# A change to a kernel

A Trainium2 kernel in Tile. Each change is traced through the code before it is run; then its result is given, and at the end why.

## The inputs

From the reference program:

~~~python
D_MODEL = 1024
BATCH = 1
SEQ = 512
DEPTH = 2
GRID_W = 64
CTX_LEN = 256
N_MIXERS = 2
N_MOD = 9
D_FF = 2816
GMLP_D_FF = 6 * D_MODEL
GMLP_HALF = GMLP_D_FF // 2
CHUNK = 128
GMLP_GROUPS = 8
HEAD_DIM = 128
N_HEADS = D_MODEL // HEAD_DIM
N_KV_HEADS = 2
Q_DIM = N_HEADS * HEAD_DIM
KV_DIM = N_KV_HEADS * HEAD_DIM
ROPE_THETA = 10000.0
Q_BLOCK = 128
LN_EPS = 1e-5
RMS_EPS = 1e-6
ALPHA = (2.0 * DEPTH) ** 0.25
BETA = (8.0 * DEPTH) ** -0.25
N_A = (DEPTH + 1) // 2
N_B = DEPTH // 2
kernel_name = "hybrid_gmlp_gqa_macaron_deepnorm_dit"
_drawn_inputs = setup_inputs
def setup_inputs(seed: int = 0) -> dict:
    key = jax.random.key(seed)
    ks = jax.random.split(key, 20)
    f32 = jnp.float32
    nrm = lambda k, shape, s: jax.random.normal(k, shape, f32) * s
    return {
        "x": nrm(ks[0], (BATCH, SEQ, D_MODEL), 1.0),
        "c": nrm(ks[1], (BATCH, D_MODEL), 1.0),
        "ctx": nrm(ks[2], (BATCH, CTX_LEN, D_MODEL), 1.0),
        "c_ctx": nrm(ks[3], (D_MODEL,), 1.0),
        "w_mod": nrm(ks[4], (DEPTH, D_MODEL, N_MOD * D_MODEL), D_MODEL ** -0.5),
        "b_mod": nrm(ks[5], (DEPTH, N_MOD * D_MODEL), 0.02),
        "ln_g": 1.0 + nrm(ks[6], (DEPTH, 3, D_MODEL), 0.02),
        "ln_b": nrm(ks[7], (DEPTH, 3, D_MODEL), 0.02),
        "ffn_w_in": nrm(ks[8], (DEPTH, 2, D_MODEL, 2 * D_FF), D_MODEL ** -0.5),
        "ffn_w_out": nrm(ks[9], (DEPTH, 2, D_FF, D_MODEL), BETA * D_FF ** -0.5),
        "gmlp_w_in": nrm(ks[10], (N_A, D_MODEL, GMLP_D_FF), D_MODEL ** -0.5),
        "gmlp_ln_g": 1.0 + nrm(ks[11], (N_A, GMLP_HALF), 0.02),
        "gmlp_ln_b": nrm(ks[12], (N_A, GMLP_HALF), 0.02),
        "gmlp_w_s": nrm(ks[13], (N_A, GMLP_GROUPS, CHUNK, CHUNK), CHUNK ** -0.5),
        "gmlp_b_s": 1.0 + nrm(ks[14], (N_A, GMLP_GROUPS, CHUNK), 0.02),
        "gmlp_w_out": nrm(ks[15], (N_A, GMLP_HALF, D_MODEL), BETA * GMLP_HALF ** -0.5),
        "attn_w_qkv": nrm(ks[16], (N_B, D_MODEL, Q_DIM + 2 * KV_DIM), D_MODEL ** -0.5),
        "attn_q_norm": 1.0 + nrm(ks[17], (N_B, HEAD_DIM), 0.02),
        "attn_k_norm": 1.0 + nrm(ks[18], (N_B, HEAD_DIM), 0.02),
        "attn_w_o": nrm(ks[19], (N_B, Q_DIM, D_MODEL), BETA * Q_DIM ** -0.5),
    }
def setup_inputs(seed=0):
    import zlib
    import numpy as np
    out = dict(_drawn_inputs(seed))
    spreads = {}
    factors = {'ctx': 6.167,
     'b_mod': 3.42,
     'gmlp_ln_g': 8.0,
     'gmlp_ln_b': 8.0,
     'gmlp_b_s': 8.0,
     'attn_q_norm': 8.0,
     'attn_k_norm': 8.0}
    for name, (base, spread) in spreads.items():
        noise = np.random.default_rng([zlib.crc32(name.encode()), seed]).standard_normal(out[name].shape)
        drawn = base * np.exp(spread * noise) if base else spread * noise
        out[name] = __import__('jax').numpy.asarray(drawn.astype(out[name].dtype))
    for name, factor in factors.items():
        out[name] = (out[name] * factor).astype(out[name].dtype)
    return out
~~~

## The kernel

This version passes the check below. Parts that the changes do not touch are left out, as marked.

~~~python
# ... lines 1 to 7 stand in the diff
AF = mybir.ActivationFunctionType
ALU = mybir.AluOpType
AX = mybir.AxisListType
P = 128
D = 1024
KD = D // P
LAT = 512
CTX = 256
NB_LAT = LAT // P
NB_CTX = CTX // P
NB = NB_LAT + NB_CTX
TOK = LAT + CTX
DEPTH = 2
N_MOD = 9
D_FF = 2816
GMLP_HALF = 3072
GMLP_CH = GMLP_HALF // P
GMLP_GROUPS = 8
HEAD_DIM = 128
N_HEADS = 8
N_KV = 2
GRID_W = 64
ALPHA = (2.0 * DEPTH) ** 0.25
LN_EPS = 1e-5
Z_EPS = LN_EPS / ALPHA**2
RMS_EPS = 1e-6
FF = D_FF // P
W_BUFS = 8
RAW_BUFS = 6
# ... lines 37 to 42 stand in the diff
OPENED = 6
KEPT, READ_BACK = 4, 10
KEPT_LAT, READ_BACK_LAT = 12, 9
AHEAD = 3
CLOSE, CLOSE_LAT = 6, 8
HALF = 3
HT = HALF * P
MOD_PLAN = [
    [(0, 2), (0, 3), (0, 4)],
    [(0, 5), (0, 6), (0, 7), (0, 8), (1, 0), (1, 1)],
    [(1, 5), (1, 2), (1, 3)],
    [(1, 6), (1, 4), (1, 7)],
    [],
    [(1, 8)],
]
class Pinned:
    def __init__(self, tc, engine):
        self.tc, self.engine = tc, engine
    def __getattr__(self, name):
        f = getattr(self.engine, name)
        def call(*args, **kwargs):
            return self.tc.keep_in_program_order(f(*args, **kwargs))
        return call
class Backbone:
    def __init__(self, tc, io):
        self.tc, self.nc, self.io = tc, tc.nc, io
        nc = tc.nc
        self.pe, self.dve, self.act = Pinned(tc, nc.tensor), nc.vector, nc.scalar
        self.sp, self.pool = Pinned(tc, nc.sync), Pinned(tc, nc.gpsimd)
    def run(self):
        tc = self.tc
        with (
            tc.tile_pool(name="const", bufs=1) as self.const,
            tc.tile_pool(name="main", bufs=1) as self.main,
            tc.tile_pool(name="small", bufs=2) as self.small,
            tc.tile_pool(name="dram", bufs=1, space=bass.MemoryType.DRAM) as self.dram,
        ):
            with ExitStack() as self.psum_stack:
                self.psum_layout(0)
                self.body()
    def psum_layout(self, pairs):
        self.psum_stack.close()
        pool = self.tc.tile_pool(name=f"psum{pairs}", bufs=8 - 2 * pairs, space=bass.MemoryType.PSUM)
        self.psum, self.pairs = self.psum_stack.enter_context(pool), pairs
    def bank(self):
        return self.psum.tile([P, 512], F32, tag="ps", name="ps")
    def pair(self):
        return self.psum.tile([P, 1024], F32, tag="pp", bufs=self.pairs, name="pp")
    def box(self, name, dt=F32R):
        return self.main.tile([P, 3072], dt, tag="box", bufs=9, name=name)
    def q(self, *shape):
        return self.main.tile([P, *shape], F32, tag="q", bufs=6, name="q")
    def sm(self, shape, name, bufs=4, dt=F32):
        if shape == [P]:
            name, bufs = "s512", 3
        return self.small.tile([P, *shape], dt, tag=name, name=name, bufs=bufs)
    def mm(self, out, lhsT, rhs, start, stop, **kw):
        self.pe.matmul(out, lhsT, rhs, start=start, stop=stop, **kw)
    def tp(self, out, in_):
        n = in_.shape[0]
        self.pe.transpose(out, in_, self.ident[0:n, 0:n])
    def split(self, hi, lo, src):
        i = self.act.copy(hi, src)
        self.dve.tensor_tensor(lo, src, hi.bitcast(F32), ALU.subtract)
        return i.ins
    def split_later(self, hi, lo, src, key=None):
        self.act.copy(hi, src)
        self.lows.append((key, lambda: self.dve.tensor_tensor(lo, src, hi.bitcast(F32), ALU.subtract)))
# ... lines 111 to 114 left out
    def slot(self, post, n=1, fills=0):
# ... lines 116 to 124 left out
    def rstd(self, var, n, mul=None, eps=LN_EPS):
        ve = self.sm([n], f"ve{n}")
        rs = self.sm([n], f"rs{n}", 8 if n == 4 else 4)
        if mul is None:
            self.dve.tensor_scalar(ve, var, eps, None, ALU.add)
        else:
            self.dve.tensor_scalar(ve, var, mul, eps, ALU.mult, ALU.add)
        self.last_rstd = self.nc.gpsimd.tensor_tensor(rs, ve, self.mhalf[:, 0:1].to_broadcast([P, n]), ALU.pow).ins
        return rs
    def weight_order(self):
        io = self.io
        jobs = []
        def ffn(l, s, strassen=True, kernel_start=False):
# ... lines 138 to 142 left out
            if strassen:
                jobs.append(("u", [cut(0, f, half) for f, half in start]))
            for f in range(FF):
                if strassen:
                    srcs = [cut(0, f, 0), cut(D_FF, f, 0), cut(D_FF, f, 1), cut(0, f, 1)]
                    jobs.append(("r" if f < OPENED else "s", srcs))
                else:
                    jobs.append(("u", [cut(o, f, half) for o in (0, D_FF) for half in range(2)]))
# ... lines 151 to 158 left out
        def out(wo, order, n):
            for x in range(0, len(order), n):
                jobs.append(("u", [piece(wo, f, half) for half in range(2) for f in order[x : x + n]]))
        def through(wo, n):
            for half, order in enumerate(Acts.orders(n, KEPT, READ_BACK)):
                jobs.append(("u", [piece(wo, f, half) for f in order]))
        wm = io["w_mod"][0].rearrange("(k p) f -> p k f", p=P)
        quarter = lambda q: [
            wm[:, 2 * j : 2 * j + 2, i * D + q * 256 : i * D + q * 256 + 256] for i in (1, 0) for j in range(4)
# ... lines 168 to 173 left out
        for cc in range(GMLP_HALF // 512):
            o = GMLP_HALF + cc * 512
            jobs.append(("u", [wi[k * P : k * P + P, o : o + 512] for k in range(KD)]))
        wi = wi.rearrange("(k p) f -> p k f", p=P)
        us = lambda j: [wi[:, 4 * half : 4 * half + 4, j * P : j * P + P] for half in range(2)]
        for j in range(GMLP_CH):
            jobs.append(("u", us(j)))
# ... lines 181 to 184 left out
        for o in (1024, 0, 512):
            jobs.append(("u", [wq[k * P : k * P + P, o : o + 512] for k in range(KD)]))
# ... lines 187 to 189 left out
        self.wsrc = [s for _, srcs in jobs for s in srcs]
        self.wraw, self.wready, self.wlive, self.raw_live, self.reserve = [], [], 0, 0, 0
        self.unit = self.units(jobs)
    def load_raw(self):
        while self.raw_live < RAW_BUFS and self.wsrc:
            src = self.wsrc.pop(0)
            raw = self.main.tile([P, 512], F32, tag="raw", bufs=RAW_BUFS, name="raw")
            dst = raw if len(src.shape) == 2 else raw[:, :].rearrange("p (a b) -> p a b", b=src.shape[2])
            self.sp.dma_start(dst, src)
            self.wraw.append(raw)
# ... lines 200 to 208 left out
    def unit_of(self, src):
        w = self.main.tile([P, 2, 512], F32R, tag="w", bufs=W_BUFS, name="w")
        self.split_later(w[:, 0], w[:, 1], src, w)
# ... lines 212 to 214 left out
    def units(self, jobs):
        dve = self.dve
        for kind, srcs in jobs:
            if kind == "u":
                for _ in srcs:
# ... lines 220 to 222 left out
                continue
            g1 = self.take()
            if kind == "s":
                yield self.unit_of(g1)
            u1, u2 = self.take(), self.take()
            s1, s2 = self.sums(), self.sums()
            dve.tensor_tensor(s1, u1, u2, ALU.add)
            dve.tensor_tensor(s2, s1, g1, ALU.subtract)
            yield self.unit_of(s2)
            dve.tensor_tensor(u1, g1, u1, ALU.subtract)
            w = self.unit_of(u1)
            self.drop(2)
            yield w
            yield self.unit_of(s1)
            g2 = self.take()
            if kind == "s":
                yield self.unit_of(g2)
            w = self.unit_of(u2)
            self.drop(1)
            yield w
            dve.tensor_tensor(s2, g2, s2, ALU.subtract)
            w = self.unit_of(s2)
            self.drop(1)
            yield w
    def pump(self, most=9):
        while self.wlive + self.reserve < W_BUFS and most:
            w = next(self.unit, None)
            if w is None:
                return
            self.wready.append(w)
            self.wlive += 1
            most -= 1
    def weights(self, n):
        while len(self.wready) < n:
            assert self.wlive + self.reserve < W_BUFS
            self.pump(1)
        out, self.wready = self.wready[:n], self.wready[n:]
        if any(key is w for key, _ in self.lows for w in out):
            self.flush()
        return out
    def release(self, n):
        self.wlive -= n
    def filler_raw(self):
        while len(self.mraw) < MRAW_BUFS and self.mseq:
            raw = self.main.tile([P, 512], F32, tag="mraw", bufs=MRAW_BUFS, name="mraw")
            self.sp.dma_start(raw, self.mseq.pop(0))
            self.mraw.append(raw)
    def next_raw(self):
        self.filler_raw()
        return self.mraw.pop(0)
    def zplace(self):
        return self.main.tile([P, 512], F32, tag="zraw", bufs=ZRAW_BUFS, name="zraw")
# ... lines 275 to 285 stand in the diff
                raw, dve = self.next_raw(), self.dve
                for c in range(nconds):
                    cs = self.cs[:, c * KD + k : c * KD + k + 1]
                    if k:
                        dve.scalar_tensor_tensor(accs[c], raw, cs, accs[c], ALU.mult, ALU.add)
                    else:
                        dve.tensor_scalar(accs[c], raw, cs, None, ALU.mult)
# ... lines 293 to 318 stand in the diff
        self.pending.append([n, f])
    def residual(self, prev, nblocks):
        for b in range(nblocks):
            self.sp.dma_start(self.z[b], self.zsrc[b])
        if prev is None:
            return
        for half in range(2):
            s = slice(half * 512, half * 512 + 512)
            rows = []
            for name in ("ln_g", "ln_b"):
                row = self.zplace()
                src = self.io[name][prev[0], prev[1], s].unsqueeze(0)
                self.sp.dma_start(row, src.to_broadcast([P, 512]))
                rows.append(row)
            for _ in range(1 if half else 3):
                yield
            for b in range(nblocks):
                z = self.z[b][:, s]
                self.dve.tensor_tensor(z, z, rows[0], ALU.mult)
                self.dve.tensor_tensor(z, z, rows[1], ALU.add)
                yield
    def residual_begin(self, prev, nblocks):
        self.zsum = [self.dram.tile([P, D], F32, name=f"zsum{b}") for b in range(nblocks)]
        self.z_begun = {(b, half) for b in range(nblocks) for half in range(2)}
        bias = self.io["ln_b"][prev[0], prev[1]].unsqueeze(0).to_broadcast([P, D])
        for b in range(nblocks):
            self.pool.dma_start(self.zsum[b], bias)
        self.zgain = [self.acc(), self.acc()]
        for half, gain in enumerate(self.zgain):
            src = self.io["ln_g"][prev[0], prev[1], half * 512 : half * 512 + 512]
            self.sp.dma_start(gain, src.unsqueeze(0).to_broadcast([P, 512]))
        self.zseq = [(b, half) for half in range(2) for b in range(nblocks)]
        self.zraw = []
        self.z_raw()
    def z_raw(self):
        while len(self.zraw) < ZRAW_BUFS - 1 and self.zseq:
            b, half = self.zseq.pop(0)
            raw = self.zplace()
            self.sp.dma_start(raw, self.zsrc[b][:, half * 512 : half * 512 + 512])
            self.zraw.append((b, half, raw))
    def residual_step(self):
        if self.zraw:
            b, half, raw = self.zraw.pop(0)
            self.z_raw()
            self.dve.tensor_tensor(raw, raw, self.zgain[half], ALU.mult)
            self.add_to_z(b, half, raw)
    def add_to_z(self, b, half, src):
        s = slice(half * 512, half * 512 + 512)
        op = ALU.add if (b, half) in self.z_begun else ALU.bypass
        self.z_begun.add((b, half))
        self.nc.gpsimd.dma_start(self.zsum[b][:, s], src, accum_op=op)
    def begin_sublayer(self, n):
        mods = [self.mod_unit(*m) for m in MOD_PLAN[n]]
        self.mseq += [
            self.io["w_mod"][l, k * P : k * P + P, i * D + half * 512 : i * D + half * 512 + 512]
            for l, i in MOD_PLAN[n]
            for half in range(2)
            for k in range(KD)
        ]
        if n == 0:
            mods.insert(0, self.vectors_rest())
        self.filler = (s for u in mods for s in u)
    def fill(self, n=1):
        for _ in range(n):
            with self.behind():
                for x in self.pending:
                    x[0] -= 1
                due = [x for x in self.pending if x[0] < 0]
                self.pending = [x for x in self.pending if x[0] >= 0]
                for _, f in due:
                    f()
                next(self.filler, None)
    @contextmanager
    def behind(self):
        with ExitStack() as stack:
            for i in (self.last_rstd, self.last_low):
                if i is not None:
                    stack.enter_context(self.tc.issue_after(i))
            yield
    def need(self, *units):
        for u in units:
            while u not in self.mod_done:
                self.fill()
    def load_gate(self, l, i, nblocks):
# ... lines 403 to 409 stand in the diff
        A = self.sm([2, KD], "modA", 2)
        B = self.sm([2, KD], "modB", 2)
        shift = self.modT[l][:, 0:nconds, i * KD : (i + 1) * KD]
        scale = self.modT[l][:, 0:nconds, (i + 1) * KD : (i + 2) * KD]
        a, b = A[:, 0:nconds], B[:, 0:nconds]
        dve.tensor_scalar(a, scale, 1.0, None, ALU.add)
        r = prev * KD
        bT = self.lnT[:, 1, r : r + KD].unsqueeze(1).to_broadcast([P, nconds, KD])
        gT = self.lnT[:, 0, r : r + KD].unsqueeze(1).to_broadcast([P, nconds, KD])
        dve.tensor_tensor(b, a, bT, ALU.mult)
        dve.tensor_tensor(b, b, shift, ALU.add)
        dve.tensor_tensor(a, a, gT, ALU.mult)
        self.A, self.B = A, B
    def new_h(self, kind, ntok=TOK):
        self.kind = kind
        if kind == "s":
            self.comb, self.made = {}, {"B11", "B21"}
            for name in ("B11", "B21"):
                self.new_comb(name)
            self.h32 = self.box("h32", F32)[:, :].rearrange("p (x k t) -> p x k t", x=2, k=4)
        else:
            self.h = [
                [self.box("h")[:, 0 : 4 * ntok].rearrange("p (k t) -> p k t", k=4) for _ in range(2)]
                for _ in range(2)
            ]
    def new_comb(self, name):
        self.comb[name] = self.box("comb")[:, :].rearrange("p (x k t) -> p x k t", x=2, k=4)
    def h_part(self, b, half):
        s = slice(b * P, b * P + P)
        if self.kind == "s":
            c = self.comb["B21" if half else "B11"]
            return c[:, 0, :, s], c[:, 1, :, s]
        return self.h[0][half][:, :, s], self.h[1][half][:, :, s]
    def hk(self, x, k):
        return self.h[x][k // 4][:, k % 4]
    def h_transposes(self, b, half):
        ps = self.bank()
        for kk in range(4):
            k = half * 4 + kk
            self.tp(ps[:, kk * P : kk * P + P], self.z[b][:, k * P : k * P + P])
        return ps
    def h_affine(self, b, half, ps, on_dve, h32):
        c = 0 if b < NB_LAT else 1
        for kk in range(4):
            k = half * 4 + kk
            s = slice(kk * P, kk * P + P)
            sc, bi = self.A[:, c, k : k + 1], self.B[:, c, k : k + 1]
            if on_dve:
                self.dve.tensor_scalar(h32[:, kk], ps[:, s], sc, bi, ALU.mult, ALU.add)
            else:
                self.act.activation(h32[:, kk], ps[:, s], AF.Identity, bias=bi, scale=sc)
    def h_modulate(self, *parts):
        out = []
        for b, half, ps, on_dve in parts:
# ... lines 464 to 468 left out
            out.append((*self.h_part(b, half), h32))
        lows = []
        for hi, lo, src in out:
            self.act.copy(hi, src)
            lows.append(
                lambda hi=hi, lo=lo, src=src: self.dve.tensor_tensor(lo, src, hi.bitcast(F32), ALU.subtract)
# ... lines 475 to 480 left out
    def combine(self):
        sub = lambda out, a, b: self.dve.tensor_tensor(out, a, b, ALU.subtract)
        cut = lambda t: t[:, :].rearrange("p (k t) -> p k t", t=P)
        at = lambda n: slice(n * P, n * P + P)
        part = lambda name, x, n: self.comb[name][:, x, :, at(n)]
        high = lambda name, n, src: self.act.copy(part(name, 0, n), src)
        def low(name, n, src):
            sub(part(name, 1, n), src, part(name, 0, n).bitcast(F32))
            if n == HALF - 1:
                self.made.add(name)
        h1, h2, t1, t4 = [], [], [], []
        for n in range(HALF):
            b = HALF + n
            banks = [self.h_transposes(b, half) for half in range(2)]
            h1.append(cut(self.z[b][:, 0:512]))
            h2.append(cut(self.z[b][:, 512:1024]))
# ... lines 497 to 501 left out
            t1.append(cut(self.zplace()))
# ... lines 503 to 507 left out
            t4.append(cut(self.main.tile([P, 512], F32, tag="mraw", bufs=MRAW_BUFS, name="t4")))
# ... lines 509 to 547 left out
    def norm_stats(self, st):
        mv = self.sm([2], "mv")
        self.dve.bn_aggr(mv, st)
        return mv, self.rstd(mv[:, 1:2], 1, eps=Z_EPS)
    def norm_bias(self, mv, rs):
        nb = self.sm([1], "nb")
        self.dve.scalar_tensor_tensor(nb, mv[:, 0:1], -1.0, rs, ALU.mult, ALU.mult)
        return nb
    def products(self, ps, b, acts, ws, first=True, last=True):
# ... lines 557 to 563 left out
    def gated(self, b, half, ps, factor, tmp=None):
        s = slice(half * 512, half * 512 + 512)
# ... lines 566 to 568 left out
        self.dve.scalar_tensor_tensor(tmp, ps, factor / ALPHA, self.gate[:, c, s], ALU.mult, ALU.mult)
        return tmp
    def accumulate(self, b, half, acts, ws, factor):
        ps = self.bank()
        self.products(ps, b, acts, ws)
        self.add_to_z(b, half, self.gated(b, half, ps, factor))
    def add_gated(self, b, half, ps, factor, st):
        z = self.z[b][:, half * 512 : half * 512 + 512]
        self.dve.tensor_tensor(z, z, self.gated(b, half, ps, factor), ALU.add)
# ... lines 578 to 580 left out
        for half in range(2):
            self.products(banks[half], b, acts, ws[half * n : half * n + n], first)
        return [lambda half=half: self.add_gated(b, half, banks[half], factor, st) for half in range(2)]
    def stats(self, nblocks):
        st = self.sm([NB, 2, 6], "st", 1)
        return [st[:, b] for b in range(nblocks)]
    def out_proj(self, acts, l, i, factor, end, prev, gate_at=2):
# ... lines 588 to 595 left out
        for half, order in enumerate(orders):
            body = n - CLOSE * half
            for x in range(body):
                f = order[x]
                (w,) = self.weights(1)
                for b in range(NB):
                    if not x:
                        if half:
                            z = self.z[b][:, 0:512]
                            adds.append((b, z, self.gated(b, 0, banks[b], factor)))
                        banks[b] = self.bank()
# ... lines 607 to 618 left out
                if adds and x:
                    b, z, tmp = adds.pop(0)
                    self.dve.tensor_tensor(z, z, tmp, ALU.add)
# ... lines 622 to 642 left out
    def out_proj_latent(self, acts, l, i, factor, end, prev):
# ... lines 644 to 649 left out
        for x in range(n - CLOSE_LAT):
            ws = self.weights(2)
            for b in range(NB_LAT):
                for half in range(2):
                    if not x:
                        banks[b, half] = self.bank()
# ... lines 656 to 700 left out
    def product(self, ps, name, go_on=False):
# ... lines 702 to 705 left out
        for k in range(4):
            s = slice(k * P, k * P + P)
# ... lines 708 to 712 left out
    def part_bank(self):
        return self.bank()[:, 0:HT]
# ... lines 715 to 726 left out
    def new_pieces(self, f):
        if f in (0, 2):
            if f == 2:
                t = self.main.tile([P, 4, HT], F32, tag="gate", bufs=1, name="pieces")
# ... lines 731 to 733 left out
        elif f == 4:
            self.pieces += [self.q(512)[:, 0:HT] for _ in range(2)]
        elif f == 5:
# ... lines 737 to 740 left out
        for f, half in seq:
            self.slot(self.open_half(f, half), 1)
            self.release(1)
    def tile_strassen(self, place, opened, fills):
        act, dve = self.act, self.dve
        T1, T2 = slice(0, HT), slice(HT, TOK)
        temp = lambda: self.q(512)[:, 0:HT]
        def step(ps, name, post, go_on=False, fills=0):
# ... lines 749 to 751 left out
        add = lambda out, a, b: dve.tensor_tensor(out, a, b, ALU.add)
# ... lines 753 to 758 left out
        step(b2, "T2", lambda: add(v, v, b2))
        w = temp()
        step(b4, "T3", lambda: add(w, v, b4), fills=fills)
        step(b3, "T1", lambda: add(w, w, b3))
# ... lines 763 to 770 left out
        def first():
            add(c, v, b4)
# ... lines 773 to 776 left out
        def second():
            add(v, v, b3)
# ... lines 779 to 796 left out
        self.slots = on
        self.dve = Pinned(self.tc, self.nc.vector) if on else self.nc.vector
        self.act = Pinned(self.tc, self.nc.scalar) if on else self.nc.scalar
    def in_proj(self, out, ws, cols, first=True, last=True):
        for x, w in enumerate(ws):
            for kk in range(4):
                k = 4 * x + kk
                s = slice(kk * P, kk * P + P)
                self.mm(out, w[:, 0, s], self.hk(0, k)[:, cols], k == 0, False)
                self.mm(out, w[:, 0, s], self.hk(1, k)[:, cols], False, False)
                self.mm(out, w[:, 1, s], self.hk(0, k)[:, cols], False, k == KD - 1)
    def opening_latent(self):
        ws = [self.weights(4) for _ in range(2)]
        banks = [[self.bank(), self.bank()] for _ in range(2)]
        early, late = slice(0, 2 * P), slice(2 * P, LAT)
# ... lines 812 to 825 left out
    def ffn_latent(self, l, i, nblocks, end, prev):
        acts = Acts(self, FF, LAT, KEPT_LAT, READ_BACK_LAT, f"act{l}{i}_")
        cols = slice(0, LAT)
# ... lines 829 to 844 left out
        for f in range(f, FF):
            pg, pu = self.bank(), self.bank()
# ... lines 847 to 858 left out
    def token_proj(self, blocks, evacuate, fills=1, between=None):
        banks = {}
        def part(w, k, b):
            s = slice(b * P, b * P + P)
# ... lines 863 to 865 left out
            self.mm(banks[b], hl, w[:, 0], False, k == KD - 1)
        if self.hooks:
            groups = [blocks[:2], blocks[2:4], blocks[4:]]
        elif between is not None:
# ... lines 870 to 873 left out
        if len(groups) > 1:
            ws = self.weights(KD)
        for group in groups:
            for b in group:
                banks[b] = self.bank()
            for k in range(KD):
                w = ws[k] if len(groups) > 1 else self.weights(1)[0]
                for b in group:
                    part(w, k, b)
                    if k == KD - 1:
# ... lines 884 to 887 left out
                if group is groups[-1]:
                    self.release(1)
                    if k < KD - 1:
# ... lines 891 to 894 left out
    def gmlp(self, l, i, nblocks, end, prev):
        nc, io, dve, act = self.nc, self.io, self.dve, self.act
        CC = GMLP_HALF // 512
        spill = [self.dram.tile([TOK, 512], F32, name=f"v_spill{cc}") for cc in range(CC)]
        vst = [self.const.tile([P, CC, 6], F32, name=f"vst{b}") for b in range(NB)]
        vbox = self.box("v", F32)
        bias = vbox[:, 3 * TOK : 3 * TOK + 4 * P].rearrange("p (n t) -> p n t", n=4)
        vbox = vbox[:, 0 : 3 * TOK].rearrange("p (n b t) -> p n b t", n=3, b=NB)
        ws_raw = {}
        def load_ws(g):
            if g < GMLP_GROUPS:
                wg = ws_raw[g] = self.sm([P], "w_s")
                self.sp.dma_start(wg, io["gmlp_w_s"][0, g])
        def group(g):
            bs, r = bias[:, g % 2], bias[:, 2 + g % 2]
            self.sp.dma_start(bs, io["gmlp_b_s"][0, g].unsqueeze(0).to_broadcast([P, P]))
            yield
            ps = self.bank()
            self.tp(ps[:, 0:P], ws_raw.pop(g))
# ... lines 914 to 916 left out
            ps = self.bank()
            self.mm(ps[:, 0 : 2 * P], self.ones, wT, True, True)
            dve.tensor_copy(r, ps[:, 0:P])
            dve.tensor_tensor(r, r, ps[:, P : 2 * P], ALU.add)
            yield wT, r, bs
        for cc in range(CC):
# ... lines 923 to 929 left out
            if cc == CC - 1:
# ... lines 931 to 933 left out
                self.later(4, lambda: next(following))
# ... lines 935 to 943 left out
        def fetch(j):
            if j < GMLP_CH:
                vr = vbox[:, j % 3]
                src = spill[j // 4][:, (j % 4) * P : (j % 4) * P + P].rearrange("(b p) c -> p b c", p=P)
                self.sp.dma_start(vr, src)
                vraw.append((j, vr))
        def normed(on_act=NB):
            j, vr = vraw.pop(0)
            for b in range(NB):
                n, r = nb[:, b : b + 1], rs[:, b : b + 1]
                if b < on_act:
                    act.activation(vr[:, b], vr[:, b], AF.Identity, bias=n, scale=r)
                else:
                    dve.tensor_scalar(vr[:, b], vr[:, b], r, n, ALU.mult, ALU.add)
# ... lines 958 to 964 left out
        for b in range(NB):
            mv = self.sm([2], "mv")
# ... lines 967 to 972 left out
        def spatial(vn, wT):
            mix = []
            for bb in range(NB // 2):
                ps = self.bank()
# ... lines 977 to 981 left out
                mix.append(ps)
            return mix
        def project():
            ws = self.weights(2)
            banks = [self.part_bank(), self.part_bank()]
            for x, ps in enumerate(banks):
                self.in_proj(ps, ws, slice(x * HT, x * HT + HT))
# ... lines 989 to 991 left out
        for j in range(GMLP_CH):
# ... lines 993 to 1005 left out
            if j and j + 1 < GMLP_CH:
                us.append(project())
# ... lines 1008 to 1010 left out
            base = self.sm([P], "base", 2)
            dve.scalar_tensor_tensor(base, r, self.sguT[:, GMLP_CH + j : GMLP_CH + j + 1], bs, ALU.mult, ALU.add)
# ... lines 1013 to 1015 left out
            base3 = base[:, :].unsqueeze(1).to_broadcast([P, 2, P])
            for step in range(2):
                for bb in range(NB // 2):
                    ph = mix[bb][:, :].rearrange("p (b s t) -> p b s t", s=2, t=P)
                    so = S3[:, 2 * bb : 2 * bb + 2]
                    dve.scalar_tensor_tensor(
                        so, ph[:, :, step], gain, so if step else base3, ALU.mult, ALU.add
                    )
            if j + 1 < GMLP_CH:
                vns.append(normed(NB if j else 3))
            for x, ps in enumerate(banks):
                cols = slice(x * HT, x * HT + HT)
# ... lines 1028 to 1036 left out
    def rms(self, x, nh):
        sq = self.q(512)[:, 0 : nh * P]
        self.act.activation(sq, x, AF.Square)
        ss = self.sm([nh], f"ss{nh}")
        self.dve.tensor_reduce(ss, sq.rearrange("p (h d) -> p h d", d=P), AX.X, ALU.add)
        return self.rstd(ss, nh, mul=1.0 / HEAD_DIM, eps=RMS_EPS)
    def rope(self, x, b):
        dve = self.dve
        t = self.rope_t[:, b].unsqueeze(1).to_broadcast([P, N_KV, 2, 64])
        w = self.q(2, N_KV, 2, 64)
        x1, x2 = x[:, :, 0:64], x[:, :, 64:128]
        for n, y in enumerate((x1, x2)):
            dve.tensor_tensor(w[:, n], y.unsqueeze(2).to_broadcast([P, N_KV, 2, 64]), t, ALU.mult)
        dve.tensor_tensor(x1, w[:, 0, :, 0], w[:, 1, :, 1], ALU.subtract)
        dve.tensor_tensor(x2, w[:, 0, :, 1], w[:, 1, :, 0], ALU.add)
    def rope_tables(self):
        self.rope_q = []
        for n in range(2):
            t = self.main.tile([P, NB_LAT, 2, 64], F32, tag="sums", bufs=2, name="rope_q")
            g = self.qk_gain[:, 0, n * 64 : n * 64 + 64].unsqueeze(1).to_broadcast([P, NB_LAT, 64])
            for x in range(2):
                self.dve.tensor_tensor(t[:, :, x], self.rope_t[:, :, x], g, ALU.mult)
            self.rope_q.append(t)
    def rope_gain(self, x, b):
# ... lines 1061 to 1063 left out
        for n, y in enumerate((x1, x2)):
            t = self.rope_q[n][:, b].unsqueeze(1).to_broadcast([P, 4, 2, 64])
            dve.tensor_tensor(w[n], y.unsqueeze(2).to_broadcast([P, 4, 2, 64]), t, ALU.mult)
        dve.tensor_tensor(x1, w[0][:, :, 0], w[1][:, :, 1], ALU.subtract)
        dve.tensor_tensor(x2, w[0][:, :, 1], w[1][:, :, 0], ALU.add)
    def transposed(self, src, dst):
        n = len(src)
        ps = self.bank()
        for x in range(n):
            self.tp(ps[:, x * P : x * P + P], src[x])
        view = ps[:, 0 : n * P].rearrange("p (n t) -> p n t", t=P)
        return lambda: self.split(dst[0], dst[1], view)
    def attention(self, l, i, nblocks, end, prev):
        nc, io, dve, act = self.nc, self.io, self.dve, self.act
# ... lines 1078 to 1088 left out
        self.sp.dma_start(self.rope_t, io["rope"].rearrange("(b p) s f -> p b s f", p=P))
# ... lines 1090 to 1111 left out
        def new_qT(half, p):
            box = self.box("qT")
            qT[half, p] = box[:, 0:2048].rearrange("p (x h t) -> p x h t", x=2, h=4)
            boxes.append(box)
            o_t[len(boxes) - 1] = box[:, 2048:3072].rearrange("p (x t) -> p x t", x=2)
        def q_transposed(half, b):
            o = slice((b % 2) * P, (b % 2) * P + P)
            dst = [qT[half, b // 2][:, x, :, o] for x in range(2)]
            for h in range(4):
                qT_of[4 * half + h, b] = [d[:, h] for d in dst]
            self.transposed([q_tok[half][b][:, h] for h in range(4)], dst)()
# ... lines 1123 to 1138 left out
        def scores(n):
# ... lines 1140 to 1143 left out
            for c in (slice(0, 512), slice(512, TOK)):
# ... lines 1145 to 1147 left out
            nm = self.sm([1], "nm")
            dve.tensor_reduce(nm, sc[:, 0:TOK], AX.X, ALU.max, negate=True)
# ... lines 1150 to 1152 left out
        def softmax(n, sc, nm, rs):
            p = pring[:, (n + 2) % 4]
            su = self.sm([1], "su")
            act.activation(p, sc[:, 0:TOK], AF.Exp, bias=nm, scale=rs, accum_out=su)
# ... lines 1157 to 1163 left out
        def probs(n, p):
            o = slice((n % 2) * P, (n % 2) * P + P)
# ... lines 1166 to 1172 left out
        def values(pr):
            h, b = units[2 * pr]
            v = vv[:, h // 4]
            po = self.bank()[:, 0 : 2 * P]
# ... lines 1177 to 1187 left out
            c = slice(b * P, b * P + 2 * P)
# ... lines 1189 to 1205 left out
        q1 = self.main.tile([P, NB_LAT, 4, P], F32, tag="gate", bufs=1, name="q_tok")
        q_tok.append([q1[:, b] for b in range(NB_LAT)])
# ... lines 1208 to 1226 left out
        for n in range(len(units)):
# ... lines 1228 to 1239 left out
            if n % 2:
                queue.append(values(n // 2))
            if n < 14 and n >= 4 and n % 3 == 1:
                q_transposed(1, n // 3 - 1)
                if n == 13:
                    self.load_gate(l, i + 2, NB_LAT)
            for b in out_at.get(n, ()):
                if b == 0:
                    wo = self.weights(8)
                    acts = outputs(0)
                for half in range(2):
                    self.accumulate(b, half, acts, wo[4 * half : 4 * half + 4], 1.0)
                if b == NB_LAT - 1:
                    self.release(8)
            if n % 2:
                self.pump(2)
            if n >= 2 and n % 3 == 2:
                self.residual_step()
        wo = self.weights(8)
        self.psum_layout(0)
        self.new_z(nblocks)
        for b in range(nblocks):
            self.sp.dma_start(self.z[b], self.zsum[b])
        st = self.stats(nblocks)
        def closing(b):
            if b == 1:
                while queue:
                    step()
            banks = [self.bank(), self.bank()]
            return self.close(b, banks, outputs(1), wo, 1.0, st[b]), st[b]
        end.run(NB_LAT, closing)
        self.release(8)
    def setup(self):
        nc, io, const = self.nc, self.io, self.const
        self.ident = const.tile([P, P], F32, name="ident")
        make_identity(nc, self.ident)
        one = const.tile([P, 1], F32, name="one")
        nc.gpsimd.memset(one, 1.0)
        self.mhalf = const.tile([P, 1], F32, name="mhalf")
        nc.gpsimd.memset(self.mhalf, -0.5)
        self.cs = const.tile([P, 2 * KD], F32, name="cs")
        self.modT = [const.tile([P, 2, N_MOD * KD], F32, name=f"modT{l}") for l in range(DEPTH)]
        self.lnT = const.tile([P, 2, DEPTH * 3 * KD], F32, name="lnT")
        self.sguT = const.tile([P, 2 * GMLP_CH], F32, name="sguT")
        self.qk_gain = const.tile([P, 2, P], F32, name="qk_gain")
        self.ones = const.tile([P, P], F32R, name="ones")
        self.bT = const.tile([P, 2 * KD], F32, name="bT")
        steps = [
            self.columns(self.cs, [io["c"][0], io["c_ctx"]], AF.Silu),
            self.columns(self.bT, [io["b_mod"][0, 0 : 2 * D]]),
        ]
        self.dve.tensor_copy(self.ones, one[:, :].to_broadcast([P, P]))
        for f in steps:
            f()
        self.csr = const.tile([P, KD, 4], F32R, name="csr")
        cs = self.cs[:, :].rearrange("p (c k) -> p k c", k=KD)
        self.last_split = self.split(self.csr[:, :, 0:2], self.csr[:, :, 2:4], cs)
    def columns(self, dst, srcs, func=None):
        rows = self.sm([P], "rows", 2)
        n = 0
        for s in srcs:
            s = s.rearrange("(k p) -> k p", p=P)
            self.sp.dma_start(rows[n : n + s.shape[0], :], s)
            n += s.shape[0]
        def finish():
            ps = self.bank()
            self.tp(ps[:, 0:n], rows[0:n, :])
            if func is None:
                src = ps[:, 0:n]
                if len(dst.shape) == 3:
                    src = src.rearrange("p (a b) -> p a b", a=dst.shape[1])
                self.dve.tensor_copy(dst, src)
            else:
                self.act.activation(dst, ps[:, 0:n], func)
        return finish
    def vectors_rest(self):
        io = self.io
        def read(*args):
            self.later(READ_LATER, self.columns(*args))
        for t, name in enumerate(("ln_g", "ln_b")):
            read(self.lnT[:, t], [io[name].rearrange("l j d -> (l j d)")])
        for t, name in enumerate(("attn_q_norm", "attn_k_norm")):
            self.sp.dma_start(self.qk_gain[:, t], io[name].to_broadcast([P, P]))
        def rest():
            read(self.sguT, [io["gmlp_ln_g"][0], io["gmlp_ln_b"][0]])
            self.dve.tensor_scalar(self.qk_gain[:, 0], self.qk_gain[:, 0], HEAD_DIM ** -0.5, None, ALU.mult)
        self.later(READ_LATER + 1, rest)
        yield
    def start(self):
        io, act, dve = self.io, self.act, self.dve
        Q = D // 4
        self.new_h("s")
        A = self.A = self.sm([2, KD], "modA", 2)
        B = self.B = self.modT[0][:, :, 0:KD]
        self.new_z(NB)
        for q in range(4):
            for b in range(HALF):
                c = slice(q * Q, q * Q + Q)
                self.nc.gpsimd.dma_start(self.z[b][:, c], io["x"][0, b * P : b * P + P, c])
        def gemv(q):
            row = self.bank()
            for n in range(2):
                for j in range(4):
                    (w,) = self.weights(1)
                    w = w[:, :, :].rearrange("p x (a b) -> p x a b", b=Q)
                    for a in range(2):
                        k = 2 * j + a
                        o = row[0:4, n * Q : n * Q + Q]
                        self.mm(o, self.csr[:, k], w[:, 0, a], k == 0, False)
                        self.mm(o, self.csr[:, k], w[:, 1, a], False, k == KD - 1)
                    self.release(1)
                    self.pump(2)
            rs = self.q(512)
            act.copy(rs[0:4, :], row[0:4, :])
            return rs
        def vectors(q, rs):
            ps = self.bank()
            for x in range(4):
                self.tp(ps[:, 4 * x : 4 * x + 4], rs[0:4, x * P : x * P + P])
            ks = slice(2 * q, 2 * q + 2)
            for n, i in enumerate((1, 0)):
                js = slice(i * KD + 2 * q, i * KD + 2 * q + 2)
                m = self.modT[0][:, :, js]
                view = ps[:, 8 * n : 8 * n + 8].rearrange("p (k s c) -> p s c k", s=2, c=2)
                dve.tensor_tensor(m, view[:, 0], self.bT[:, js].unsqueeze(1).to_broadcast([P, 2, 2]), ALU.add)
                dve.tensor_tensor(m, view[:, 1], m, ALU.add)
                if i:
                    dve.tensor_scalar(A[:, :, ks], m, 1.0, None, ALU.add)
        def latent(q):
            banks = [self.bank(), self.bank()]
            for x, ps in enumerate(banks):
                for b in range(HALF):
                    k = 2 * q + x
                    self.tp(ps[:, b * P : b * P + P], self.z[b][:, k * P : k * P + P])
            def finish():
                for x, ps in enumerate(banks):
# ... lines 1376 to 1378 left out
                    if x == 0:
                        act.activation(h32, ps[:, 0:HT], AF.Identity, bias=bi, scale=sc)
                    else:
                        dve.tensor_scalar(h32, ps[:, 0:HT], sc, bi, ALU.mult, ALU.add)
# ... lines 1383 to 1388 left out
        for q in range(4):
# ... lines 1390 to 1393 left out
            if q == 2:
                for b in range(HALF, NB):
                    src = io["x"][0, b * P : b * P + P] if b < NB_LAT else io["ctx"][0, (b - NB_LAT) * P : (b - NB_LAT) * P + P]
                    self.sp.dma_start(self.z[b], src)
# ... lines 1398 to 1403 left out
    def new_z(self, nblocks):
        self.z = []
        for b in range(nblocks):
            if b % HALF == 0:
                box = self.box("z", F32)
            self.z.append(box[:, (b % HALF) * D : (b % HALF) * D + D])
    def body(self):
# ... lines 1411 to 1413 left out
        self.mod_done, self.mod_sent, self.mods, self.zhat = set(), set(), {}, None
        self.last_rstd = self.last_low = None
        self.lows, self.slots, self.filler = [], False, iter(())
# ... lines 1417 to 1429 left out
        for n, (f, l, i, nblocks, _) in enumerate(plan):
# ... lines 1431 to 1434 left out
class Acts:
    def __init__(self, k, n, ntok, keep, back, name):
        self.k, self.n, self.ntok, self.back = k, n, ntok, back
        self.per, self.keep, self.free = 3072 // (2 * ntok), keep, n - keep
        self.dram = [k.dram.tile([P, ntok], F32, name=f"{name}{f}") for f in range(self.free)]
        self.at, self.raw, self.order, self.fresh = {}, {}, Acts.orders(n, keep, back), 0
# ... lines 1441 to 1449 left out
    def place(self, f):
        k = self.k
        if f < self.free:
# ... lines 1453 to 1456 left out
            def done(cols, src):
                if cols.stop == self.ntok:
                    k.pool.dma_start(self.dram[f], to)
# ... lines 1460 to 1464 left out
        return None, lambda cols, src: k.split_later(m[:, 0, cols], m[:, 1, cols], src)
    def feed(self, half, most):
        wanted = self.wanted[half]
        while len(self.raw) < most and wanted:
            f = wanted.pop(0)
            parts = []
            for o in range(0, self.ntok, self.width):
                raw = self.k.q(512)[:, 0 : self.width]
                cols = slice(o, o + self.width)
                self.k.sp.dma_start(raw, self.dram[f][:, cols])
                parts.append((cols, raw))
# ... lines 1476 to 1490 left out
class End:
    def __init__(self, k, n, l, j, nxt):
        self.k, self.n, self.l, self.j, self.nxt = k, n, l, j, nxt
    def begin(self, nblocks):
# ... lines 1495 to 1497 left out
        if self.nxt is None:
            rows = k.box("rows", F32)
            self.g, self.b = rows[:, 0:D], rows[:, D : 2 * D]
            for t, name in ((self.g, "ln_g"), (self.b, "ln_b")):
                k.sp.dma_start(t, k.io[name][self.l, self.j].unsqueeze(0).to_broadcast([P, D]))
# ... lines 1503 to 1507 left out
        k.zhat = [k.dram.tile([P, D], F32, name=f"zhat{self.n}_{b}") for b in range(blocks)]
# ... lines 1509 to 1513 left out
    def inner(self, nblocks, close):
        k = self.k
        lows = []
        for b in range(nblocks):
# ... lines 1518 to 1521 left out
            for add in adds[1:]:
                add()
            mv, rs = k.norm_stats(st)
            final = b == nblocks - 1 and nblocks == NB_LAT
            if 0 < b <= self.early:
                banks = [k.h_transposes(b - 1, half) for half in range(2)]
                if final:
                    parts = [(b - 1, 0, banks[0], False), (b - 1, 1, banks[1], True)]
                    nb = k.norm_bias(mv, rs)
                    k.act.activation(k.z[b], k.z[b], AF.Identity, bias=nb, scale=rs)
# ... lines 1532 to 1539 left out
            if not final:
                k.act.activation(k.z[b], k.z[b], AF.Identity, bias=nb, scale=rs)
# ... lines 1542 to 1548 left out
    def last(self, nblocks, close):
# ... lines 1550 to 1552 left out
        for b in range(nblocks):
            adds, st = close(b)
            for add in adds:
                add()
            mv = k.sm([2], "mv")
# ... lines 1558 to 1561 left out
            if b == nblocks - 1:
                z, mu = k.z[b], mv[:, 0:1]
                for s in (slice(0, 512), slice(512, D)):
                    k.dve.scalar_tensor_tensor(z[:, s], z[:, s], mu, self.g[:, s], ALU.subtract, ALU.mult)
                for s in (slice(0, 512), slice(512, D)):
                    k.dve.scalar_tensor_tensor(z[:, s], z[:, s], rs, self.b[:, s], ALU.mult, ALU.add)
                    k.sp.dma_start(k.io["out"][0, b * P : b * P + P, s], z[:, s])
                break
            nb = k.norm_bias(mv, rs)
            def late(b=b, rs=rs, nb=nb):
                for eng, s in ((k.dve, slice(0, 512)), (k.nc.gpsimd, slice(512, D))):
                    z = k.z[b][:, s]
                    k.act.activation(z, z, AF.Identity, bias=nb, scale=rs)
                    eng.tensor_tensor(z, z, self.g[:, s], ALU.mult)
                    eng.tensor_tensor(z, z, self.b[:, s], ALU.add)
                    k.sp.dma_start(k.io["out"][0, b * P : b * P + P, s], z)
def backbone(tc, io):
    Backbone(tc, io).run()
_INS = [
    "x", "c", "ctx", "c_ctx", "w_mod", "b_mod", "ln_g", "ln_b", "ffn_w_in", "ffn_w_out",
# ... lines 1582 to 1584 left out
def rope_table():
    import numpy as np
# ... lines 1587 to 1589 left out
    rows, cols = (t // GRID_W).astype(np.float32), (t % GRID_W).astype(np.float32)
    ang = np.concatenate([rows[:, None] * freqs, cols[:, None] * freqs], axis=1)
    return np.ascontiguousarray(np.stack([np.cos(ang), np.sin(ang)], axis=1).astype(np.float32))
def kernel(**inputs):
    import numpy as np
    import concourse.bacc as bacc
    from concourse.bass_utils import run_bass_kernel_spmd
    nc = bacc.Bacc("TRN2", target_bir_lowering=False, num_devices=1)
    arrays, io = {}, {}
    for name in _INS + ["rope"]:
        a = rope_table() if name == "rope" else np.ascontiguousarray(inputs[name])
        arrays[f"in_{name}_dram"] = a
        io[name] = nc.dram_tensor(
            f"in_{name}_dram", a.shape, mybir.dt.from_np(a.dtype), kind="ExternalInput"
        ).ap()
    io["out"] = nc.dram_tensor("out_0_dram", (1, LAT, D), F32, kind="ExternalOutput").ap()
# ... lines 1606 to 1609 left out
~~~

## The check

Each version is built for the chip and then run in the instruction-level simulator with its race detector on. The run must end, and the outputs must be finite and agree with the reference within bounds. A version can fail by a data race, a semaphore race, a deadlock, NaN or inf, wrong values, a read of memory that it has not written, or a refusal by the build. The simulator fills memory that was never written with NaN and refuses most reads of bytes that still belong to an earlier tile. Tile gives a tile its slot at its first write; tiles of one tag take their slots in the order in which the code first writes them, while other ready work may be reordered; a deadlock over slots is found when the kernel is built.

## Change 1, to the kernel above

~~~diff
--- before.py
+++ after.py
@@ -1,7 +1,7 @@
 from contextlib import ExitStack, contextmanager, nullcontext
 import concourse.bass as bass
 import concourse.tile as tile
-from concourse import bass_isa, mybir
+from concourse import mybir
 from concourse.masks import make_identity
 F32 = mybir.dt.float32
 F32R = mybir.dt.float32r
@@ -37,6 +37,7 @@
 MRAW_BUFS = 3
 ZRAW_BUFS = 3
 READ_LATER, TURN_LATER = 4, 7
+PARTIAL = 16
 FIRST_OPEN = [(2, 0), (3, 0), (4, 0)]
 SECOND_OPEN = [(2, 1), (0, 0), (3, 1), (1, 0), (4, 1), (0, 1), (5, 0), (1, 1), (5, 1)]
 OPEN = [(0, 0), (1, 0), (0, 1), (2, 0), (1, 1), (3, 0), (2, 1), (4, 0), (3, 1), (5, 0), (4, 1), (5, 1)]
@@ -275,11 +276,8 @@
     def acc(self):
         return self.main.tile([P, 512], F32, tag="acc", bufs=4, name="acc")
     def mod_unit(self, l, i):
-        nc, io = self.nc, self.io
         nconds = self.nconds(l, i)
-        m = self.mods[l, i] = self.dram.tile([2, D], F32, name=f"mod{l}{i}")
-        for c in range(nconds):
-            self.pool.dma_start(m[c : c + 1, :], io["b_mod"][l, i * D : i * D + D].unsqueeze(0))
+        m = self.mods[l, i] = self.dram.tile([nconds, P, D], F32, name=f"mod{l}{i}")
         for half in range(2):
             accs = [self.acc() for _ in range(nconds)]
             for k in range(KD):
@@ -293,26 +291,41 @@
                 self.filler_raw()
                 if k < KD - 1:
                     yield
-            s = slice(half * 512, half * 512 + 512)
             for c in range(nconds):
-                nc.gpsimd.partition_all_reduce(accs[c], accs[c], P, bass_isa.ReduceOp.add)
-                nc.gpsimd.dma_start(m[c : c + 1, s], accs[c][0:1, :], accum_op=ALU.add)
+                self.pool.dma_start(m[c, :, half * 512 : half * 512 + 512], accs[c])
             yield
-        self.mod_sent.add((l, i))
-        if i % 3 == 2:
-            self.mod_done.add((l, i))
-        elif {(l, i - i % 3), (l, i - i % 3 + 1)} <= self.mod_sent:
-            self.later(READ_LATER, lambda: self.mod_columns(l, i - i % 3))
+        bias = self.io["b_mod"][l, i * D : i * D + D].unsqueeze(0).unsqueeze(0)
+        def fold(n):
+            if n == P:
+                self.pool.dma_start(m[:, 0:1], bias.to_broadcast([nconds, 1, D]), accum_op=ALU.add, max_dma_last_dim=4096)
+            else:
+                self.pool.dma_start(m[:, 0:n], m[:, n : 2 * n], accum_op=ALU.add, max_dma_last_dim=4096)
+            if n > (1 if i % 3 == 2 else PARTIAL):
+                self.later(0, lambda: fold(n // 2))
+                return
+            self.mod_sent.add((l, i))
+            if i % 3 == 2:
+                self.mod_done.add((l, i))
+            elif {(l, i - i % 3), (l, i - i % 3 + 1)} <= self.mod_sent:
+                self.later(0, lambda: self.mod_columns(l, i - i % 3))
+        self.later(0, lambda: fold(P))
     def nconds(self, l, i):
         return 2 if (l, i) < (1, 5) else 1
     def mod_columns(self, l, i):
         n = self.nconds(l, i)
-        srcs = [self.mods[l, x][c : c + 1, :] for c in range(n) for x in (i, i + 1)]
-        view = self.modT[l][:, 0:n, i * KD : (i + 2) * KD]
-        f = self.columns(view, [s.rearrange("o d -> (o d)") for s in srcs])
-        assert TURN_LATER > READ_LATER
+        rows = self.sm([4, P], "rows4", 1)
+        for c in range(n):
+            for x in range(2):
+                src = self.mods[l, i + x][c, 0:PARTIAL].rearrange("r (k p) -> (r k) p", p=P)
+                self.sp.dma_start(rows[:, 2 * c + x], src)
         def finish():
-            f()
+            ps = self.bank()
+            for x in range(2 * n):
+                self.tp(ps[:, x * P : x * P + P], rows[:, x])
+            for c in range(n):
+                src = ps[:, 2 * c * P : 2 * (c + 1) * P].rearrange("p (x r k) -> p x k r", x=2, r=PARTIAL)
+                dst = self.modT[l][:, c, i * KD : (i + 2) * KD].rearrange("p (x k) -> p x k", x=2)
+                self.dve.tensor_reduce(dst, src, AX.X, ALU.add)
             self.mod_done.update({(l, i), (l, i + 1)})
         self.later(TURN_LATER - READ_LATER, finish)
     def later(self, n, f):
@@ -403,7 +416,7 @@
         self.need((l, i))
         gate = self.main.tile([P, 2, D], F32, tag="gate", bufs=1, name="gate")
         for c in range(2 if nblocks > NB_LAT else 1):
-            self.sp.dma_start(gate[:, c], self.mods[l, i][c : c + 1, :].to_broadcast([P, D]))
+            self.sp.dma_start(gate[:, c], self.mods[l, i][c, 0:1].to_broadcast([P, D]))
         self.gate = gate
     def mod_vectors(self, l, i, nconds, prev):
         dve = self.dve
~~~

### Trace

1. The hunks in order.
- Import: `bass_isa` is dropped.
- `PARTIAL = 16` is added.
- `mod_unit` head: DRAM tile `m` grows from `[2, D]` to `[nconds, P, D]`; the plain bias DMA goes.
- `mod_unit` tail: `partition_all_reduce` and the one-row accumulate go. Each `accs[c]` (tag `acc`, 4 slots) is stored whole into `m[c, :, half]`. `fold` adds the bias into row 0, then halves the rows by DRAM-to-DRAM accumulating DMAs on `self.pool`, chained by `later(0, ...)`. `mod_sent` and `mod_done` move into the last fold.
- `mod_columns`: new SBUF tile `rows4` `[128, 4, 128]` fp32, one buffer; up to four loads, up to four transposes into one `ps` bank, a `tensor_reduce` per condition into `modT`.
- `load_gate`: reads `mods[l, i][c, 0:1]`.

2. Is the removed import still needed? The only printed use of `bass_isa` is the deleted all-reduce line. Closed for the printed lines.

3. Is all of `m` written before a fold reads it? For half 0 and 1 and each c, `m[c, :, half*512 : half*512+512]` receives 128 rows of 512 columns. The two halves cover all 1024 columns of every `c < nconds`. `later(0, lambda: fold(P))` stands after the half loop, so all stores are traced before the first fold. The bias accumulate lands on row 0, already written by plain stores. No NaN source here.

4. The fold arithmetic.
- `fold(128)`: row 0 += bias for each c. The source repeats over c, and the destination names each element once. The Trainium skill, "DMA: Bandwidth & Descriptors", allows a repeating source and puts accumulate on the GpSimd queue only; `self.pool` wraps `nc.gpsimd`.
- `fold(64)`: rows 0:64 += rows 64:128; `fold(32)`: 0:32 += 32:64; `fold(16)`: 0:16 += 16:32. Source and destination are disjoint each time.
- For `i % 3 != 2`, `16 > 16` is false and the chain stops with 16 partial rows, the bias once in row 0.
- For gates the chain continues with 8, 4, 2, 1; `fold(1)` does row 0 += row 1, so row 0 is the full sum plus bias, which `[c, 0:1]` in `load_gate` reads.
The values agree with the old all-reduce up to summation order.

5. Are the folds ordered? The same page says that a shared queue does not order two DMAs and that an accumulate must wait for the earlier DMA on the same bytes. `fold(64)` writes rows 0:64, `fold(32)` reads 32:64 and updates 0:32: a read after write on one pool tile. `m` comes from `self.dram.tile`, whose accesses Tile tracks and turns into semaphore waits. The order rests on that tracked tile, not on the queue. The readers on `self.sp` hang on the same tile, and they are traced only after `mod_sent` or `mod_done` is set inside the last fold.

6. The `later(0)` chain by hand. `fill` decrements each entry, 0 becomes -1, it is due, `self.pending` is rebuilt, then `f()` appends the next fold to the new list. One fold runs per fill: 4 fills for shift and scale, 8 for a gate. Is `mod_columns` called exactly once per pair? Unit (0,3) reaches `fold(16)` first with (0,4) not in `mod_sent`; (0,4) starts 16 yields later and triggers it. For (1,3) in sublayer 2 and (1,4) in sublayer 3, and (1,6) then (1,7), the later unit triggers it likewise. The final `later(0, fold(P))` runs when the generator is resumed after its last `yield`, as the old `mod_sent.add` did. `need` loops `self.fill()` until `mod_done` holds the unit, so longer chains still finish. A `need` for a unit of the current `filler` also resumes it.

7. The load into `rows`. `[c, 0:16]` is 16 rows of 1024 contiguous elements; row stride 1024 = 8 × 128, so `(r k)` merges into 128 rows of stride 128. Partition index is `r*8 + k`, matching `rows[:, 2c+x]` of shape `[128, 128]`. With n = 1, for (1,6), only slices 0 and 1 are written, and `range(2 * n)` transposes only those. No unwritten byte is read.

8. Transposes and reduce. Each `tp` writes 128 fp32 columns; four fill 512 columns, one 2 KiB bank, in disjoint ranges with nothing accumulating. Column `x*128 + r*8 + k` holds partial r of chunk k. For condition c the slice `2c*128 : 2(c+1)*128` is `(x r k)` with k = 256/32 = 8 = KD; the view `p x k r` puts r innermost, and `AX.X` sums its 16 entries into `[128, 2, 8]`. The destination `modT[l][:, c, i*8 : (i+2)*8]` as `(x k)` has that shape. One PSUM input, SBUF output, fp32 throughout: legal on VectorE. The read follows the transposes through the tile's dependencies, and the old `finish` also took one bank, so the bank count is unchanged.

9. Slots. `rows4` has one buffer: written at `mod_columns`, last read three fills later in `finish`. The next call comes at least a unit later, so its load on the pinned SP queue waits for its slot only on transposes traced before it. The `acc` slots are now freed by one store each, and the Pool queue's fold waits depend only on earlier DMAs. No cycle appears.

10. SBUF space. `rows4` adds 4 × 128 × 4 = 2048 bytes per partition. Printed tags, in KiB:
- main: box 108, q 12, w 32, raw 12, mraw 6, zraw 6, acc 8, gate 8, sums 4 (2 × 2) = 196.
- const: ident 0.5, ones 0.5, modT 2 × 576 B, lnT 384 B, sguT 192 B, qk_gain 1, vst 6 × 144 B, cs, bT, csr and scalars about 0.4: near 5 KiB.
- small: s512 1.5, st 288 B, modA and modB 256 B, rstd and statistic tiles roughly 2: about 4 KiB.
In bytes: 200,704 + about 5,100 + about 4,000 = about 209,800; with `rows4`, about 211,850. The Trainium skill, "SBUF — State Buffer", gives about 208 KiB usable, about 212,800 bytes, leaving about 1,000. The allocations of `rope_t` (2 KiB if separate), `wT` and `pring` lie in lines left out, so the total cannot be closed.

11. The new keyword `max_dma_last_dim=4096`. The Trainium skill gives 2048 elements as the most for the DMA's inline add. A row of `m` is 1024 elements, 4096 bytes; but `m[:, 0:n]` is contiguous over n rows, 65,536 elements for n = 64, and must be cut. Read as bytes the cut is 1024 elements, inside the limit; read as elements it exceeds 2048. The Trainium skill does not say which unit applies; 4096 equals the row's byte count exactly.

12. Weighing. No certain fault shows in the printed lines: coverage, fold arithmetic, index order and trace order all close. Two possible build refusals remain: SBUF space with a margin smaller than `rows4`, then the keyword's cut. The riskiest new access is `fold(32)` reading rows that `fold(64)` accumulates; `self.dram.tile([nconds, P, D], ...)` closes it by making them tracked accesses. The version is expected to pass, with a refusal by the build the likeliest alternative.

Verdict before the run: it passes the check (chance of passing: 62 in 100).

### Result

The version passed the check.

## Why change 1 passed

A near version deadlocked:

~~~text
DeadlockException: Deadlock detected!
Tile s512_7135 (needed by I-7136, InstDMACopy from kernel.py::65) is waiting for a slot of tag 's512' (without tag= or offset=, a tile's tag is its name) of pool 'small' (bufs=3); all of that tag's slots are held by s512_7129, s512_7131, s512_7133.
If the tiles on a line above must be live at the same time, raise bufs= for their tag or give some of them another tag.
  line 1621, in kernel: with tile.TileContext(nc) as tc:
~~~

From that version to this one:

~~~diff
--- before.py
+++ after.py
@@ -314,15 +314,13 @@
     def mod_columns(self, l, i):
         n = self.nconds(l, i)
-        rows = []
+        rows = self.sm([4, P], "rows4", 1)
         for c in range(n):
-            for x in (i, i + 1):
-                row = self.sm([P], "rows", 4)
-                src = self.mods[l, x][c, 0:PARTIAL].rearrange("r (k p) -> (r k) p", p=P)
-                self.sp.dma_start(row, src)
-                rows.append(row)
+            for x in range(2):
+                src = self.mods[l, i + x][c, 0:PARTIAL].rearrange("r (k p) -> (r k) p", p=P)
+                self.sp.dma_start(rows[:, 2 * c + x], src)
         def finish():
             ps = self.bank()
-            for x, row in enumerate(rows):
-                self.tp(ps[:, x * P : x * P + P], row)
+            for x in range(2 * n):
+                self.tp(ps[:, x * P : x * P + P], rows[:, x])
             for c in range(n):
                 src = ps[:, 2 * c * P : 2 * (c + 1) * P].rearrange("p (x r k) -> p x k r", x=2, r=PARTIAL)
@@ -1311,5 +1309,5 @@
         self.last_split = self.split(self.csr[:, :, 0:2], self.csr[:, :, 2:4], cs)
     def columns(self, dst, srcs, func=None):
-        rows = self.sm([P], "rows", 4)
+        rows = self.sm([P], "rows", 2)
         n = 0
         for s in srcs:
~~~

The tightest spot is slot space for the up to four partial-row loads in `mod_columns`. All four must stay live until `finish` transposes them. The rule comes from the code: `sm` turns any shape `[P]` into `name, bufs = "s512", 3`, whatever name and count the caller passes.

The near version called `self.sm([P], "rows", 4)` once per `(c, x)`. With `n = 2` that is 2 × 2 = 4 tiles on a tag with 3 slots. The fourth load needs a slot, but `finish`, which releases the first three, is traced four fills after it, and `self.pe` and `self.sp` are `Pinned` to program order, so the transposes are not free to move ahead. The message names tag 's512', bufs=3, three holders and a waiting InstDMACopy; the numbers 7129, 7131, 7133 and 7135 step by two, as four `row` tiles with one load each would. The only other line that differs, the count in `columns`, is overridden by `sm` and changes nothing. Tile found this while building, so no program existed.

`rows = self.sm([4, P], "rows4", 1)` keeps this version right: `[4, P]` is not `[P]`, so one tile with its own tag holds all four slices. `columns` also uses 's512' in the passing kernel, but takes one tile per call; `vectors_rest` opens two, and the third comes from `later(READ_LATER + 1, rest)`, after those two finish.

The fold order rests on Tile tracking the DRAM tile `m`. A chip run: not run.

The trace in hindsight. One count is false: step 9 says `finish` reads `rows4` three fills later, but an entry is due only below zero, so `later(3, finish)` runs on the fourth fill. That is still well inside the 16 fills of a unit, so the step's conclusion stands. Step 9 decided it: one `rows4` tile, whose next load waits for its slot only on transposes traced earlier; steps 3 to 5 and 7 closed coverage, fold order and index order. The trace counted 's512' only as bytes in step 10 and never weighed the `[P]` override in `sm` against `mod_columns`, which is why `rows4` needs its own shape. Step 10 rested on left-out allocations (`rope_t`, `wT`, `pring`) and rough const and small sums; step 11 guessed the unit of `max_dma_last_dim`; step 2 covered printed lines only. The pass settles that SBUF fits and the build accepts the keyword; it does not settle how the accumulating DMAs behave on a chip.

To carry over. When new code allocates several tiles that stay live until a deferred reader, read the allocation helper for the tag and `bufs` it really applies, and count the live tiles against that number.
